# A change to a kernel

A Trainium2 kernel in Tile for eight cores. Each change is traced through the code before it is run; then its result is given, and at the end why.

## The inputs

From the reference program:

~~~python
D_MODEL = 1024
BATCH = 1
SEQ = 256
DEPTH = 2
GRID_W = 64
CTX_LEN = 256
GLA_HEADS = 4
GLA_DK = 32
GLA_DV = 64
GLA_GATE_RANK = 16
GLA_GATE_NORM = 16.0
GLA_CHUNK = 64
GQA_HEADS = 8
GQA_KV_HEADS = 2
GQA_GROUP = GQA_HEADS // GQA_KV_HEADS
GQA_HD = 64
DIFF_HEADS = 4
DIFF_QK = 32
DIFF_V = 64
ROPE_THETA = 10000.0
Q_BLOCK = 128
NORM_EPS = 1e-6
MIX_WIDTH = GLA_HEADS * GLA_DV + GQA_HEADS * GQA_HD + DIFF_HEADS * DIFF_V
IN_WIDTHS = (GLA_HEADS * GLA_DK, GLA_HEADS * GLA_DK, GLA_HEADS * GLA_DV, GLA_HEADS * GLA_DV,
             GLA_GATE_RANK, GLA_GATE_RANK,
             GQA_HEADS * GQA_HD, GQA_KV_HEADS * GQA_HD, GQA_KV_HEADS * GQA_HD,
             DIFF_HEADS * 2 * DIFF_QK, DIFF_HEADS * 2 * DIFF_QK, DIFF_HEADS * DIFF_V)
IN_WIDTH = sum(IN_WIDTHS)
D_FF = 2816
N_EXPERTS = 8
TOP_K = 2
D_FF_EXPERT = 3584
N_DENSE = (DEPTH + 1) // 2
N_MOE = DEPTH // 2
kernel_name = "hybrid_gla_gqa_diffattn_moe_dit_block"
~~~

## The kernel

This version passes the check below. Parts that the changes do not touch are left out, as marked.

~~~python
import math
import numpy as np
import concourse.bass as bass
from concourse import mybir
F32 = mybir.dt.float32
BF = mybir.dt.bfloat16
H16 = mybir.dt.float16
AF = mybir.ActivationFunctionType
OP = mybir.AluOpType
AX = mybir.AxisListType
ET = mybir.EngineType
GRP = [list(range(8))]
ALL = ("core_a", "core_b", "hbm")
EPS = 1e-6
CAP0 = 80
CAP = 96
KB = 1024
def input_shard_spec():
    return {
        "w_mod": (None, ALL, None),
        "ffn_gate": (None, None, ALL),
        "ffn_up": (None, None, ALL),
# ... lines 23 to 58 left out
def kernel(tc, ins, outs):
    nc = tc.nc
    V, S, G, PE, SP = nc.vector, nc.scalar, nc.gpsimd, nc.tensor, nc.sync
    from contextlib import ExitStack
    with ExitStack() as es:
        mem = es.enter_context(tc.sbuf_pool(name="mem", bufs=1))
        pp = es.enter_context(tc.psum_pool(name="pp", bufs=8))
        with tc.manual_schedule(engines={ET.PE, ET.Activation, ET.DVE, ET.SP}):
            _body(tc, nc, V, S, G, PE, SP, ins, outs, mem, pp)
def _body(tc, nc, V, S, G, PE, SP, ins, outs, mem, pp):
    cnt = [0]
    def T(name, shape, dt, off):
        assert off % 32 == 0, (name, off)
        n = 1
        for d in shape[1:]:
            n *= d
        nb = n * mybir.dt.size(dt)
        assert off + nb <= 208 * KB, (name, off, nb)
        return mem.tile(shape, dt, name=name, tag=name, offset=off)
    class Region:
        def __init__(self, lo, hi, *more):
            self.p, self.hi, self.more = lo, hi, list(more)
        def __call__(self, name, shape, dt):
            n = 1
            for d in shape[1:]:
                n *= d
            nb = (n * mybir.dt.size(dt) + 31) // 32 * 32
            while self.p + nb > self.hi and self.more:
                self.p, self.hi = self.more.pop(0)
            t = T(name, shape, dt, self.p)
            self.p += nb
            assert self.p <= self.hi, (name, self.p, self.hi)
            return t
    def ps(dt=F32):
        cnt[0] += 1
        return pp.tile([128, 512 if dt == F32 else 1024], dt, name=f"ps{cnt[0]}", tag="ps")
    def mm(out, lhsT, rhs, start=True, stop=True):
        return PE.matmul(out, lhsT, rhs, start=start, stop=stop)
    def warm(n, a=None, b=None):
        p = ps()
        for _ in range(n):
            mm(p[:], fg[:, 0, 0:128] if a is None else a, fu[:].rearrange("p k n -> p (k n)")[:, 0:512] if b is None else b)
    FR32 = mybir.dt.float32r
    def mmr(out, lhsT, rhs, start=True, stop=True):
        return PE.matmul(out, lhsT.bitcast(FR32), rhs.bitcast(FR32), start=start, stop=stop)
    def act(out, in_, f, **kw):
        return S.activation(out, in_, f, **kw)
    def bc(ap, axis, n):
        ap = ap.unsqueeze(axis)
        sh = list(ap.shape)
        sh[axis] = n
        return ap.broadcast_to(sh)
    def sync_after(dma, ins_):
        tc.add_manual_dep(dma.ins, ins_.ins.name, mybir.DependencyInfo(mybir.DependencyClass.Sync, mybir.DependencyReason.DATA), reason="pace loads")
    def bcast(out_ap, in_ap, pat, kind="rearrange", stream="x", **kw):
        with tc.collective(replica_groups=GRP, shared_outs=[out_ap], sems=1, stream=stream) as cc:
            (r,) = cc.sems
            inc = cc.remote_dma_broadcast_einops(out_ap, in_ap, remote_sem=r, **{kind: pat}, **kw)
            cc.wait_inc(r, inc, acquire=[out_ap])
# ... lines 118 to 122 left out
    MO = 36 * KB
    GS = 24 * KB
    x_d, ctx_d = ins["x"], ins["ctx"]
    def acopy(o, i):
        act(o, i, AF.Copy)
# ... lines 128 to 130 left out
    wm = [zA("wm0a", [128, 2048], BF), zA("wm0b", [128, 4096], BF), T("wm1", [128, 6144], BF, 60 * KB)]
# ... lines 132 to 135 left out
    NW = 544
# ... lines 137 to 140 left out
    HOFF = 108 * KB
    Hs = [T(f"H{l}", [128, 2, 8, 512], H16, HOFF) for l in range(2)]
    WT = [T("WT0", [128, 8, NW], BF, 132 * KB + 512), T("WT1", [128, 8, NW], BF, 124 * KB)]
# ... lines 144 to 165 left out
    triT = tabc[:, 0:128]
# ... lines 167 to 173 left out
    VA = per("VA", [128, 2], F32)
# ... lines 175 to 187 left out
    def vload(t, r0, n, src, c0=0, c1=128):
        SP.dma_start(out=t[r0:r0 + n, c0:c1], in_=src)
# ... lines 190 to 195 left out
    WCOL = [
# ... lines 197 to 201 left out
    def load_wt(l, i0, i1):
        wv = ins["w_in"][l].rearrange("(k p) n -> p k n", p=128)
        for i, (dst, src, n_) in enumerate(WCOL[i0:i1]):
            d = SP.dma_start(out=WT[l][:, :, dst:dst + n_], in_=wv[:, :, bass.ds(src, n_)])
            if i == 0:
                first = d
        return first
    def dup_wt(l):
        for dst in (288, 352):
            (G.tensor_copy if l else acopy)(WT[l][:, :, dst:dst + 32], WT[l][:, :, dst - 32:dst])
# ... lines 212 to 217 left out
    def small_loads():
        vload(vec2, 48, 8, ins["norm_f"][:].rearrange("(k p) -> k p", p=128))
        for r0, nm, c0, c1 in ((68, "gqa_q_norm", 0, 64), (70, "gqa_k_norm", 0, 64), (72, "diff_norm", 64, 128), (76, "gla_norm", 0, 32)):
            vload(vec2, r0, 2, ins[nm][:, :], c0, c1)
        for i, nm in enumerate(("diff_lam_q1", "diff_lam_k1", "diff_lam_q2", "diff_lam_k2")):
            SP.dma_start(out=lamr[0:1, i], in_=ins[nm][:, :].rearrange("l d -> (l d)").unsqueeze(0))
    def load_a2(l):
        a = a2b[l]
        SP.dma_start(out=a[0:16, 64:96], in_=ins["gla_a2_f"][l])
        SP.dma_start(out=a[16:32, 96:128], in_=ins["gla_a2_b"][l])
        SP.dma_start(out=a[32:33, 64:96], in_=ins["gla_ab_f"][l].unsqueeze(0))
        SP.dma_start(out=a[32:33, 96:128], in_=ins["gla_ab_b"][l].unsqueeze(0))
    def load_wo(l):
        return SP.dma_start(out=wo[l][:], in_=ins["w_out"][l].rearrange("(k p) n -> p k n", p=128))
    idb = per("idb", [128, 128], BF)
    idh = per("idh", [128, 128], H16)
    trib = per("trib", [128, 128], BF)
    ones = per("ones", [1, 128], F32)
    c64 = per("c64", [128, 64], F32)
# ... lines 237 to 240 left out
    def rsq(out, in_, r0=0, r1=128):
        act(out, in_, AF.Ln, bias=epst[r0:r1])
        act(out, out, AF.Exp, scale=-0.5)
    VT = per("VT", [128, 78], F32)
    BT = per("BT", [128, 96], F32)
    XB = {}
    MG = [per(f"MG{l}", [128, 48, 2], F32) for l in range(2)]
    Aa, Af = [None, None], [None, None]
    gf64 = per("gf64", [128, 8, 2], F32)
    mgr = Region(102 * KB, 108 * KB)
    def mod_mm(w, pm):
        for j in range(w.shape[1] // 128):
            mm(pm[:, 4 * j:4 * j + 4], w[:, 128 * j:128 * j + 128], cT[:])
        return pm
    def mod_x(l, j0, j1, pm):
        nj = j1 - j0
        mp = per(f"mp{l}{j0}", [128, nj, 2], F32)
        pmv = pm[:, 0:4 * nj].rearrange("p (b f) -> p b f", f=4)
        V.tensor_copy(mp[:], pmv[:, :, 0:2])
        last = V.tensor_tensor(mp[:], mp[:], pmv[:, :, 2:4], OP.add)
        mg = XB["mg", l, j0] = mgr(f"mg{l}{j0}", [128, 8, 2 * nj], F32)
        bcast(mg[:], mp[:].rearrange("p b w -> p (b w)"), "R p f -> S p R f", kind="repeat", stream="m")
        return last
    def mod_r(l, j0, j1):
        d = MG[l][:, j0:j1]
        V.tensor_reduce(d.rearrange("p b w -> p (b w)"), XB["mg", l, j0][:].rearrange("p r f -> p f r"), AX.X, OP.add)
        return V.tensor_tensor(d, d, bc(BT[:, 48 * l + j0:48 * l + j1], 2, 2), OP.add)
    def mod_a(l):
        a1 = per(f"Aa{l}", [128, 8, 2], F32)
        V.tensor_scalar(a1[:], MG[l][:, 8:16], 1.0, None, OP.add)
        V.tensor_tensor(a1[:], a1[:], bc(VT[:, 16 + 8 * l:24 + 8 * l], 2, 2), OP.mult)
        Aa[l] = a1
    def mod_f(l):
        a2 = per(f"Af{l}", [128, 8, 2], F32)
        V.tensor_scalar(a2[:], MG[l][:, 32:40], 1.0, None, OP.add)
        V.tensor_tensor(a2[:], a2[:], bc(VT[:, 32 + 8 * l:40 + 8 * l], 2, 2), OP.mult)
        Af[l] = a2
        if l == 0:
            V.tensor_scalar(gf64[:], MG[0][:, 40:48], 64.0, None, OP.mult)
# ... lines 280 to 284 left out
    XS_, CS_ = slice(0, 256), slice(256, 512)
    pm0 = mod_mm(wm[0], ps())
    mp0_i = mod_x(0, 0, 16, pm0)
    V.tensor_copy(idb[:], ident)
    V.tensor_copy(idh[:], ident)
    for a in a2b:
        G.tensor_copy(a[64:96, 32:64], ident[64:96, 64:96])
    for t_, sl in ((Kt, CS_), (Qt, CS_), (Kx, XS_), (Qx, XS_)):
# ... lines 293 to 305 left out
    PE.transpose(pv_[:, 0:128], vec[:], idb[:])
    warm(14, wm[0][:, 0:128], wm[0][:, 0:512])
    sync_after(load_wt(0, 0, 11), mp0_i)
    SP.dma_start(out=tab[:], in_=tab_d[:, 128:1024])
# ... lines 310 to 312 left out
    small_loads()
    SP.dma_start(out=wm[1][:], in_=ins["w_mod"][0, :, 2048:6144])
    SP.dma_start(out=tabc[:], in_=tab_d[:, 1024:1408])
    SP.dma_start(out=wm[2][:], in_=ins["w_mod"][1])
    load_a2(1)
    SP.dma_start(out=rtb[:], in_=ins["moe_router"][0].rearrange("(k p) e -> p k e", p=128))
# ... lines 319 to 330 left out
    def ssq(g):
        a, b = 2 * g, 2 * g + 1
        act(sqj[0][:], xr[:, a], AF.Square, scale=1.0 / 32, accum_out=ssx[:, a:a + 1])
        V.tensor_tensor_reduce(out=sqj[1][:], in0=xr[:, b], in1=xr[:, b], scale=1.0 / 1024, scalar=0.0, op0=OP.mult, op1=OP.add, accum_out=ssx[:, b:b + 1])
    def ssr(g):
        rsq(ssx[:, 2 * g:2 * g + 2], ssx[:, 2 * g:2 * g + 2])
    def xnorm(g, i):
        for t in (2 * g + i,):
            if t == 1:
                act(xn[t][:], xr[:, t], AF.Copy, scale=ssx[:, t:t + 1])
            else:
                V.tensor_scalar(xn[t][:], xr[:, t], ssx[:, t:t + 1], None, OP.mult)
    pts = {}
    def h0_pe(c2, g):
        pt = pts[c2, g] = ps()
        for ci in range(2):
            c = 2 * c2 + ci
            for t in range(2):
                PE.transpose(pt[:, 256 * ci + 128 * t:256 * ci + 128 * t + 128], xn[2 * g + t][:, 128 * c:128 * c + 128], ident)
    def h0_ev(c2, g):
        H = Hs[0]
        xt = xt_[c2]
        sl = slice(256 * g, 256 * g + 256)
        for ci in range(2):
            c = 2 * c2 + ci
            src = pts[c2, g][:, 256 * ci:256 * ci + 256]
            if g and c2 == 3:
                V.tensor_scalar(xt[:, ci], src, Aa[0][:, c, g:g + 1], MG[0][:, c, g:g + 1], OP.mult, OP.add)
            else:
                act(xt[:, ci], src, AF.Identity, bias=MG[0][:, c, g:g + 1], scale=Aa[0][:, c, g:g + 1])
        G.tensor_copy(H[:, 0, 2 * c2:2 * c2 + 2, sl], xt[:])
    def h0_lo(c2, g):
        H = Hs[0]
        xt = xt_[c2]
        sl = slice(256 * g, 256 * g + 256)
        cc_ = slice(2 * c2, 2 * c2 + 2)
        V.tensor_tensor(H[:, 1, cc_, sl], xt[:], H[:, 0, cc_, sl], OP.subtract)
# ... lines 368 to 373 left out
    xnorm(0, 1)
    mod_r(0, 0, 16)
    mod_a(0)
    for c2 in range(4):
# ... lines 378 to 382 left out
    def late_consts():
        pv2 = ps(BF)
        PE.transpose(pv2[:, 0:128], vec2[:], idb[:])
        V.tensor_copy(VT[:, 48:56], pv2[:, 48:56])
        V.tensor_copy(VT[:, 68:78], pv2[:, 68:78])
        V.memset(wcol[:, 0:2], 32 ** -0.5)
        V.memset(wcol[:, 2:4], 1.0)
        V.tensor_scalar(wcol[0:64, 0:2], VT[0:64, 68:70], 0.125, None, OP.mult)
        V.tensor_copy(wcol[0:64, 2:4], VT[0:64, 70:72])
        for l in range(2):
            V.tensor_scalar(dnw[:, l:l + 1], VT[:, 72 + l:73 + l], 1.0 - lam0[l], None, OP.mult)
    def own_x():
        pxo = ps(BF)
        for c in range(8):
            PE.transpose(pxo[:, 64 * c:64 * c + 64], xo[:, 128 * c:128 * c + 128], idb[0:64, 0:64])
        act(xT[:].rearrange("p c t -> p (c t)"), pxo[:, 0:512], AF.Copy)
    def lam():
        lamp = per("lamp", [1, 2, 64], F32)
        V.tensor_tensor(lamp[:], lamr[:, 0::2], lamr[:, 1::2], OP.mult)
        lams = per("lams", [1, 4], F32)
        V.tensor_reduce(lams[:], lamp[:].rearrange("o i (l d) -> o (i l) d", l=2), AX.X, OP.add)
        lame = per("lame", [1, 4], F32)
        act(lame[:], lams[:], AF.Exp)
        yield
        lamd = per("lamd", [1, 2], F32)
        V.tensor_tensor(lamd[:], lame[:, 2:4], lame[:, 0:2], OP.subtract)
        lamn = per("lamn", [1, 2], F32)
        for l in range(2):
            V.tensor_scalar(lamn[:, l:l + 1], lamd[:, l:l + 1], -lam0[l], None, OP.add)
        plam = ps()
        last = mm(plam[:, 0:2], ones[0:1, :], lamn[:])
        yield last
        V.tensor_copy(nlam[:], plam[:, 0:2])
        V.tensor_copy(trib[:], triT)
    stt_ = per("stt", [128, 12, 4], F32)
    ownR = [Region(26 * KB, 36 * KB), Region(132 * KB + 512, 141 * KB)]
    def mix(l):
        at = Region(AT0, KQ0, (KQ0 + 6 * KB, 208 * KB))
        n = f"_{l}"
        nq = 512 if l == 0 else 256
        nt = nq // 128
        W = WT[l]
        H = Hs[l]
        bP = [at(f"P{l}_{i}", [128, 512], H16) for i in range(4)]
        bT = [at(f"PT{l}_{i}", [128, 512], H16) for i in range(4)]
        bD = [at(f"D{l}_{i}", [128, 128], H16) for i in range(4)]
        sqk = at("sqk" + n, [64, 512], F32)
        sqq = at("sqq" + n, [64, nq], F32)
        K2 = at("K2" + n, [96, 256], F32)
        Q2 = at("Q2" + n, [96, 256], F32)
        va = at("va" + n, [128, 4, 160], H16)
        Lg = at("Lg" + n, [128, 512], F32)
        Ep = at("Ep" + n, [128, 512], F32)
        Em = at("Em" + n, [128, 512], F32)
        sc = at("sc" + n, [128, 512], F32)
        kd = at("kd" + n, [128, 512], F32)
        qd = at("qd" + n, [128, nq], F32)
        kr = at("kr" + n, [128, 4, 64], F32)
        vg = at("vg" + n, [128, 4, 32], F32)
        KV = at("KV" + n, [128, 8, 32], F32)
        dec = at("dec" + n, [128, 8], F32)
        At = at("At" + n, [128, 4, 128], H16)
        A2 = at("A2" + n, [128, 4, 128], H16)
        os_ = at("os" + n, [32, nq], F32)
        ng = nq // 256
        OG = at("OG" + n, [32, 8, 2, ng, 32], F32)
        def ogv(i, g):
            return OG[:, :, i, g]
        def tv(ap):
            return ap.rearrange("p (s t) -> p s t", t=32)
        OAs = [at(f"OA{g}" + n, [128, 256], F32) for g in range(nq // 256)]
        rcol = at("rcol" + n, [128, 4], F32)
        Bk, Bq, B2, B3 = ps(), ps(), ps(), ps()
        ALL_, XS, CS = slice(0, 512), slice(0, 256), slice(256, 512)
        QS = slice(0, nq)
        gp = {}
        def stat(j):
            return stt_[:, (8 if l else 0) + j]
        def projk(c, hl, cols=ALL_):
            i_ = mm(Bk[:, cols], W[:, c, 128:256], H[:, hl, c, cols], c == 0 and hl == 0, c == 7 and hl == 1)
            if cols == CS:
                XB.setdefault(("first", l), i_)
        def projq(c, hl, cols=QS):
            mm(Bq[:, cols], W[:, c, 0:128], H[:, hl, c, cols], c == 0 and hl == 0, c == 7 and hl == 1)
        def proj3(c, cols=ALL_):
            mm(B3[:, cols], W[:, c, 256:384], H[:, 0, c, cols], c == 0, c == 7)
        def vproj(tp):
            pvv = gp["v", tp] = ps()
            for t2 in range(2):
                t = 2 * tp + t2
                for c in range(8):
                    mm(pvv[:, 160 * t2:160 * t2 + 160], H[:, 0, c, 128 * t:128 * t + 128], W[:, c, 384:544], c == 0, c == 7)
        def vevac(tp):
            pvw = gp["v", tp][:, 0:320].rearrange("p (t n) -> p t n", t=2)
            act(va[:, 2 * tp:2 * tp + 2], pvw, AF.Copy)
            act(vg[:, 2 * tp:2 * tp + 2], pvw[:, :, 0:32], AF.Copy)
        def k_sq(sl):
            act(sqk[:, sl], Bk[0:64, sl], AF.Square)
        def k_ss(sl):
            if "pk" not in gp:
                gp["pk"] = ps()
            mmr(gp["pk"][0:64, sl], c64[0:64, 0:64], sqk[:, sl])
        def k_r(sl):
            rsq(Rk[0:64, sl], gp["pk"][0:64, sl], 0, 64)
        def k_t(sl):
            V.scalar_tensor_tensor(Kt[0:96, sl], Bk[0:96, sl], wcol[:, 2 + l:3 + l], Rk[:, sl], OP.mult, OP.mult)
        def k_rope_pe():
            gp["rk"] = ps()
            mm(gp["rk"][0:96, XS], perm[0:96, 0:96], Kt[0:96, XS])
        def k_rope():
            V.tensor_tensor(K2[:], Kt[0:96, XS], cosT[0:96], OP.mult)
            V.tensor_tensor(Kx[0:96], gp["rk"][0:96, XS], sinT[0:96], OP.mult)
            V.tensor_tensor(Kx[0:96], Kx[0:96], K2[:], OP.add)
        def q_t():
            act(Qt[0:96, QS], Bq[0:96, QS], AF.Copy, scale=wcol[:, l:l + 1])
            act(sqq[:, QS], Bq[0:64, QS], AF.Square)
        def q_rope_pe():
            gp["rq"] = ps()
            mm(gp["rq"][0:96, XS], perm[0:96, 0:96], Qt[0:96, XS])
        def q_pr():
            gp["pr"] = ps()
            for t in range(nt):
                mmr(gp["pr"][:, 2 * t:2 * t + 2], sqq[0:64, 128 * t:128 * t + 128], c64[0:64, 0:2])
        def q_rope():
            V.tensor_tensor(Q2[:], Qt[0:96, XS], cosT[0:96], OP.mult)
            V.tensor_tensor(Qx[0:96], gp["rq"][0:96, XS], sinT[0:96], OP.mult)
            V.tensor_tensor(Qx[0:96], Qx[0:96], Q2[:], OP.add)
        def q_r():
            rsq(rcol[:, 0:nt], gp["pr"][:, 0:2 * nt:2])
        def g_p4(sl):
            V.tensor_copy(p4[0:32, sl], Bk[96:128, sl])
            if sl.start < nq:
                V.tensor_copy(p4[64:96, sl], Bq[96:128, sl])
        def g_z(sl):
            mm(B2[:, sl], a2b[l][:], p4[:, sl])
        def g_ls(sl):
            act(Lg[:, sl], B2[:, sl], AF.Abs)
            act(Lg[:, sl], Lg[:, sl], AF.Exp, scale=-1.0)
            act(Lg[:, sl], Lg[:, sl], AF.Ln, bias=1.0)
        def g_mn(sl):
            V.scalar_tensor_tensor(Lg[:, sl], B2[:, sl], 0.0, Lg[:, sl], OP.min, OP.subtract)
        def scan_f(sl):
            V.tensor_tensor_scan(sc[64:96, sl], Em_c[64:96, sl], Lg[64:96, sl], 0.0, OP.mult, OP.add)
        def scan_b(sl):
            rv = slice(sl.stop - 1, sl.start - 1 if sl.start else None, -1)
            V.tensor_tensor_scan(sc[96:128, rv], Em_c[96:128, rv], Lg[96:128, rv], 0.0, OP.mult, OP.add)
        def decays(sl, q):
            act(Em[64:128, sl], sc[64:128, sl], AF.Exp, scale=-1.0 / 16)
            act(Ep[64:128, sl], sc[64:128, sl], AF.Exp, scale=1.0 / 16)
            if q:
                act(Ep[32:64, QS], Lg[32:64, QS], AF.Exp)
        def kdqd(sl, q):
            V.tensor_tensor(kd[64:128, sl], B3[64:128, sl], Em[64:128, sl], OP.mult)
            if q:
                V.scalar_tensor_tensor(qd[64:128, QS], B3[0:64, QS], 32 ** -0.5, Ep[64:128, QS], OP.mult, OP.mult)
            cs = slice(sl.start // 64, sl.stop // 64)
            V.tensor_copy(dec[64:96, cs], Ep[64:96, sl.start + 63:sl.stop:64])
            V.tensor_copy(dec[96:128, cs], Ep[96:128, sl.start:sl.stop:64])
        def kr_pe(sl):
            pkr = gp["kr"] = ps()
            for t in range(sl.start // 128, sl.stop // 128):
                PE.transpose(pkr[:, 64 * t:64 * t + 64], kd[64:128, 128 * t:128 * t + 128], ident[64:128, 64:128])
        def kr_ev(sl):
            t0, t1 = sl.start // 128, sl.stop // 128
            act(kr[:, t0:t1].rearrange("p t d -> p (t d)"), gp["kr"][:, 64 * t0:64 * t1], AF.Copy)
        def a_pe():
            AFp, ABp = gp["A"] = ps(), ps()
            for t in range(nt):
                c_ = slice(128 * t, 128 * t + 128)
                mm(AFp[:, c_], kd[64:96, c_], qd[64:96, c_])
                mm(ABp[:, c_], kd[96:128, c_], qd[96:128, c_])
        def a_ev():
            AFp, ABp = gp["A"]
            V.tensor_tensor(At[:, 0:nt], AFp[:, QS].rearrange("p (t c) -> p t c", t=nt), bc(mfT, 1, nt), OP.mult)
            V.tensor_tensor(A2[:, 0:nt], ABp[:, QS].rearrange("p (t c) -> p t c", t=nt), bc(mbT, 1, nt), OP.mult)
        def kv_pe(sl):
            kvf, kvb = gp["kv"] = ps(), ps()
            for ch in range(sl.start // 64, sl.stop // 64):
                t, hf = ch // 2, 64 * (ch % 2)
                dst = kvf if ch % 2 == 0 else kvb
                mm(dst[64:128, 64 * t:64 * t + 32], kr[hf:hf + 64, t, :], vg[hf:hf + 64, t, :])
        def kv_ev(sl):
            decb = bc(dec[64:128], 2, 32)
            t0, t1 = sl.start // 128, sl.stop // 128
            for i, kvp in enumerate(gp["kv"]):
                c_ = slice(2 * t0 + i, 2 * t1 + i - 1, 2)
                V.tensor_tensor(KV[64:128, c_], kvp[64:128, 64 * t0:64 * t1].rearrange("p (t e) -> p t e", e=64)[:, :, 0:32], decb[:, c_], OP.mult)
        def states():
            fo = [4, 5, 6, 7, 0, 1, 2, 3]
            bo = [7, 6, 5, 4, 3, 2, 1, 0]
            for i in range(7):
                for (E_, lo, hi, od) in ((V, 64, 96, fo), (V, 96, 128, bo)):
                    a, b = od[i], od[i + 1]
                    E_.scalar_tensor_tensor(St[lo:hi, b], St[lo:hi, a], dec[lo:hi, a:a + 1], KV[lo:hi, a], OP.mult, OP.add)
        def rs():
            V.tensor_tensor(Ep[32:64, QS], B2[32:64, QS], Ep[32:64, QS], OP.mult)
        def o_pe1():
            oT = gp["o"] = ps()
            for t in range(nt):
                c_ = slice(128 * t, 128 * t + 128)
                mm(oT[0:32, c_], va[:, t, 0:32], At[:, t, :], t == 0, False)
                mm(oT[0:32, c_], va[:, t, 0:32], A2[:, t, :], False, False)
        def o_pe2():
            for ch in range(nq // 64):
                c2 = slice(64 * ch, 64 * ch + 64)
                mm(gp["o"][0:32, c2], St[64:128, ch, :], qd[64:128, c2], False, ch == nq // 64 - 1)
        def o_ev():
            act(os_[:, QS], gp["o"][0:32, QS], AF.Square)
            for g in range(nq // 256):
                sl = slice(256 * g, 256 * g + 256)
                V.scalar_tensor_tensor(ogv(0, g), tv(gp["o"][0:32, sl]), VT[0:32, 76 + l:77 + l], tv(Ep[32:64, sl]), OP.mult, OP.mult)
        def o_ss():
            pss = ps()
            mmr(pss[0:32, QS], c64[0:32, 0:32], os_[:, QS])
            for g in range(nq // 256):
                act(ogv(1, g), tv(pss[0:32, 256 * g:256 * g + 256]), AF.Copy)
        def send_g():
            RB = ownR[0](f"RB{l}", [32, 8, 2 * ng * 32], F32)
            bcast(RB[:], OG[:].rearrange("p s i g t -> p s (i g t)"), "R p S f -> S p R f", stream="g")
            RBv = RB[:].rearrange("p r (i g t) -> p r i g t", i=2, g=ng)
            for g in range(ng):
                XB["RB", l, g] = RBv[:, :, :, g]
        oap = [None, None]
        sps, ptps = {}, {}
        def jg(j):
            return j // 4, (j // 2) % 2, j % 2
        def nk(j):
            return 256 if j >= 4 else 512
        def score(pr, halves=(0, 1)):
            g, qt, _ = jg(2 * pr)
            if 2 * pr not in sps:
                sps[2 * pr], sps[2 * pr + 1] = ps(), ps()
            s0, s1 = sps[2 * pr], sps[2 * pr + 1]
            if g == 0:
                q_ = slice(128 * qt, 128 * qt + 128)
                for (dst, ksrc, kc) in [((XS, Kx, XS), (CS, Kt, CS))[h_] for h_ in halves]:
                    for sp, r in ((s0, slice(0, 64)), (s1, slice(64, 128))):
                        mm(sp[:, dst], Qx[r, q_], ksrc[r, kc])
            else:
                q_ = slice(256 + 128 * qt, 384 + 128 * qt)
                for sp, r in ((s0, slice(0, 64)), (s1, slice(64, 128))):
                    mm(sp[:, XS], Qt[r, q_], Kt[r, CS])
        def rmax(j):
            g, qt, m = jg(j)
            st = stat(j)
            V.tensor_reduce(st[:, 0:1], sps[j][:, 0:nk(j)], AX.X, OP.max, negate=True)
            if m == 0:
                V.tensor_tensor(st[:, 0:1], st[:, 0:1], rcol[:, 2 * g + qt:2 * g + qt + 1], OP.mult)
        def expo(j):
            g, qt, m = jg(j)
            st = stat(j)
            kw = {"scale": rcol[:, 2 * g + qt:2 * g + qt + 1]} if m == 0 else {}
            act(bP[j % 4][:, 0:nk(j)], sps[j][:, 0:nk(j)], AF.Exp, bias=st[:, 0:1], accum_out=st[:, 2:3], **kw)
        def diag(j):
            st = stat(j)
            V.reciprocal(st[:, 3:4], st[:, 2:3])
            V.tensor_scalar(bD[j % 4][:], idh[:], st[:, 3:4], None, OP.mult)
        def transp(j):
            p = ptps[j] = ps()
            for kt in range(nk(j) // 128):
                mm(p[:, 128 * kt:128 * kt + 128], bP[j % 4][:, 128 * kt:128 * kt + 128], bD[j % 4][:])
        def evac(j):
            act(bT[j % 4][:, 0:nk(j)], ptps[j][:, 0:nk(j)], AF.Copy)
        def pvm(j):
            g, qt, m = jg(j)
            if oap[g] is None:
                oap[g] = ps()
            nkt = nk(j) // 128
            qc = slice(128 * qt, 128 * qt + 128)
            for kt in range(nkt):
                mm(oap[g][64 * m:64 * m + 64, qc], va[:, 2 * g + kt, 32 + 64 * m:96 + 64 * m], bT[j % 4][:, 128 * kt:128 * kt + 128], kt == 0, kt == nkt - 1)
        def send_a(g):
            V.tensor_copy(OAs[g][:], oap[g][:, 0:256])
            RA = XB["RA", l, g] = ownR[g](f"RA{l}{g}", [128, 8, 32], F32)
            bcast(RA[:], OAs[g][:].rearrange("p (s t) -> p s t", s=8), "R p S t -> S p R t", stream="xc"[g])
        if l == 0:
            lg_ = lam()
            def pr_(c2, cols):
                for hl in range(2):
                    for c in (2 * c2, 2 * c2 + 1):
                        projk(c, hl, cols)
                        projq(c, hl, cols)
            h0_ev(0, 0)
            ssr(1)
            xnorm(1, 0)
            h0_lo(0, 0)
            xnorm(1, 1)
            h0_ev(1, 0)
            h0_lo(1, 0)
            pr_(0, XS)
# ... lines 673 to 684 left out
            for c2 in range(4):
                h0_ev(c2, 1)
                h0_lo(c2, 1)
                if c2 == 3:
                    next(lg_)
                pr_(c2, CS)
            next(lg_)
            late_consts()
            k_sq(ALL_)
            act(sqq[:, QS], Bq[0:64, QS], AF.Square)
            g_p4(ALL_)
# ... lines 696 to 700 left out
            for c in range(2, 4):
                proj3(c)
            g_z(ALL_)
            g_ls(ALL_)
            k_t(ALL_)
            for c in range(4, 7):
                proj3(c)
            q_rope_pe()
            q_pr()
            proj3(7)
            k_rope_pe()
            vproj(0)
            q_rope()
            k_rope()
            g_mn(ALL_)
            scan_f(ALL_)
            scan_b(ALL_)
            score(0)
            for _ in lg_:
                pass
            q_r()
            own_x()
            vproj(1)
            vevac(0)
            score(1)
            vevac(1)
            decays(ALL_, False)
            rmax(0)
            expo(0)
            kdqd(ALL_, True)
            kr_pe(ALL_)
            rmax(1)
            kr_ev(ALL_)
            kv_pe(ALL_)
            expo(1)
            act(Ep[32:64, QS], Lg[32:64, QS], AF.Exp)
            rmax(2)
            diag(0)
            rmax(3)
            kv_ev(ALL_)
            a_pe()
            diag(1)
            transp(0)
            states()
            expo(2)
            transp(1)
            evac(0)
            a_ev()
            evac(1)
            expo(3)
            pmb = mod_mm(wm[1], ps())
            pvm(0)
            pvm(1)
            diag(2)
            diag(3)
            rs()
            transp(2)
            transp(3)
            o_pe1()
            o_pe2()
            evac(2)
            evac(3)
            mod_x(0, 16, 48, pmb)
            o_ev()
            o_ss()
            score(2)
            pvm(2)
            pvm(3)
            send_g()
            rmax(4)
            expo(4)
            rmax(5)
            expo(5)
            score(3)
            send_a(0)
            XB["lamd"] = mod_r(0, 16, 48)
            diag(4)
            diag(5)
            rmax(6)
            expo(6)
            transp(4)
            transp(5)
            def ctx_tail():
                rmax(7)
                expo(7)
                evac(4)
                evac(5)
                yield
                diag(6)
                diag(7)
                transp(6)
                transp(7)
                pvm(4)
                pvm(5)
                evac(6)
                evac(7)
                yield
                pvm(6)
                pvm(7)
                send_a(1)
                yield
            return ctx_tail
        else:
            def pk_(sl):
                for c in range(8):
                    for hl in range(2):
                        projk(c, hl, sl)
            def p3_(sl):
                for c in range(8):
                    proj3(c, sl)
            def layer1(fo1):
                def step():
                    next(fo1, None)
                for c in range(8):
                    for hl in range(2):
                        projq(c, hl)
                step()
                moe_load(2, after=XB["pf", 1], part=(0,))
                step()
                q_t()
                pk_(XS)
                q_rope_pe()
                step()
                step()
                q_pr()
                g_p4(XS)
                k_sq(XS)
                g_z(XS)
                p3_(XS)
                k_ss(XS)
                q_rope()
                q_r()
                k_r(XS)
                g_ls(XS)
                vproj(0)
                k_t(XS)
                g_mn(XS)
                k_rope_pe()
                vevac(0)
                k_rope()
                scan_f(XS)
                scan_b(XS)
                pk_(CS)
                g_p4(CS)
                k_sq(CS)
                p3_(CS)
                k_ss(CS)
                k_r(CS)
                decays(XS, True)
                k_t(CS)
                score(0, (0,))
                g_z(CS)
                score(0, (1,))
                g_ls(CS)
                kdqd(XS, True)
                g_mn(CS)
                kr_pe(XS)
                score(1)
                scan_f(CS)
                scan_b(CS)
                kr_ev(XS)
                rmax(0)
                expo(0)
                rmax(1)
                decays(CS, False)
                expo(1)
                kdqd(CS, False)
                vproj(1)
                kr_pe(CS)
                a_pe()
                diag(0)
                diag(1)
                kr_ev(CS)
                vevac(1)
                rmax(2)
                expo(2)
                kv_pe(XS)
                kv_ev(XS)
                rmax(3)
                expo(3)
                kv_pe(CS)
                kv_ev(CS)
                a_ev()
                transp(0)
                transp(1)
                evac(0)
                evac(1)
                o_pe1()
                states()
                diag(2)
                diag(3)
                rs()
                transp(2)
                transp(3)
                evac(2)
                evac(3)
                o_pe2()
                o_ev()
                pvm(0)
                pvm(1)
                o_ss()
                send_g()
                pvm(2)
                pvm(3)
                send_a(0)
                warm(5, wgs[0][:, 0, 0:128], wgs[1][:, 0])
            return layer1
    def rr(*gens):
        gens = [g for g in gens]
        while gens:
            for g in list(gens):
                try:
                    next(g)
                except StopIteration:
                    gens.remove(g)
    X1 = {}
    NV = {}
    def wout(l, g, xin):
        own = ownR[g]
        RA, RB = XB["RA", l, g], XB["RB", l, g]
        n = f"{l}{g}"
        cat = own("cat" + n, [128, 8, 32], H16)
        ssp = own("ssp" + n, [32, 4, 32], F32)
        dd = own("dd" + n, [128, 4, 32], F32)
        dq_ = own("dq" + n, [128, 4, 32], F32)
        XB["dd", l, g] = V.scalar_tensor_tensor(dd[64:128], RA[64:128, 1::2], nlam[64:128, l:l + 1], RA[64:128, 0::2], OP.mult, OP.add)
        act(dq_[64:128], dd[64:128], AF.Square)
        V.tensor_tensor(ssp[:], RB[:, 0::2, 1], RB[:, 1::2, 1], OP.add)
        yield
        pd = ps()
        XB["pd", l] = mmr(pd[64:128, 0:128], c64[64:128, 0:64], dq_[64:128].rearrange("p h t -> p (h t)"))
        V.tensor_copy(cat[0:64, 2:6], RA[0:64, 0::2])
        V.tensor_copy(cat[64:128, 2:6], RA[0:64, 1::2])
        rsq(ssp[:], ssp[:], 0, 32)
        yield
        rsq(dq_[64:128].rearrange("p h t -> p (h t)"), pd[64:128, 0:128], 64, 128)
        for j in range(4):
            V.tensor_tensor(cat[32 * j:32 * j + 32, 0:2], RB[:, j::4, 0], ssp[:, j // 2::2], OP.mult)
        yield
        for j in range(2):
            V.scalar_tensor_tensor(cat[64 * j:64 * j + 64, 6:8], dd[64:128, j::2], dnw[64:128, l:l + 1], dq_[64:128, j::2], OP.mult, OP.mult)
        py = ps()
        ko = [2, 3, 4, 5, 0, 1, 6, 7]
        for kk in ko:
            for c in range(8):
                mm(py[:, 32 * c:32 * c + 32], wo[l][:, kk, 128 * c:128 * c + 128], cat[:, kk], kk == ko[0] and c == 0, kk == ko[-1] and c == 7)
        if l:
            warm(4, wgs[0][:, 0, 0:128], wgs[1][:, 0])
        yield
        X1[l, g] = resid(xin, py, MG[l][:, 16:24, g], f"x{l}1_{g}")
        yield
    def resid(xin, psrc, gate, name, reg=None):
        x1 = x01[int(name[-1])] if name[:3] == "x01" else (reg or per)(name, [128, 8, 32], F32)
        V.tensor_tensor(x1[:], psrc[:, 0:256].rearrange("p (c t) -> p c t", c=8), bc(gate, 2, 32), OP.mult)
        V.tensor_tensor(x1[:], x1[:], xin, OP.add)
        return x1
    def norm_mod(x1, A_, B_, name, reg, out16=None):
        v = reg(name, [128, 8, 32], F32)
# ... lines 959 to 962 left out
        NV[name], NV[name + "u"] = v, u
        yield
        V.tensor_reduce(r1[:], v[:].rearrange("p c t -> p t c"), AX.X, OP.add)
        p = ps()
        mmr(p[:, 0:32], c1k[:], r1[:])
        yield
        rsq(r1[:], p[:, 0:32])
        yield
        if B_ is None:
            V.tensor_tensor(out16 if out16 is not None else v[:], u[:], bc(r1[:], 1, 8), OP.mult)
            return
        w = reg(name + "w", [128, 8, 32], F32) if name == "v2" else u
        V.tensor_tensor(w[:], u[:], bc(r1[:], 1, 8), OP.mult)
# ... lines 976 to 981 left out
    FP = [fb(f"FP{g}", [128, 8, 8, 32], H16) for g in (1, 0)][::-1]
    FR = [(fb, fb1)[g](f"FR{g}", [128, 8, 256], H16) for g in range(2)]
# ... lines 984 to 986 left out
    def ffn_in(g):
        own = ownR[g]
        h2 = own(f"h2{g}", [128, 256], H16)
        yield from norm_mod(X1[0, g], Af[0][:, :, g], MG[0][:, 24:32, g], f"v0{g}", own, h2[:].rearrange("p (c t) -> p c t", c=8))
        bcast(H2[g][:].rearrange("p r c t -> p r (c t)"), h2[:], "R p f -> S p R f", kind="repeat", stream="xc"[g])
    PGS = {}
    def ffn_up_mm(g):
        pgs = {}
        for b in range(3):
            m = 128 if b < 2 else 96
            for nm, w in (("g", fg), ("u", fu)):
                if b != 1:
                    pgs[nm, b] = ps()
                p = pgs[nm, b - b % 2]
                sl = slice(256 * (b % 2), 256 * (b % 2) + 256)
                for c in range(8):
                    i_ = mm(p[0:m, sl], w[:, c, 128 * b:128 * b + m], H2[g][:, :, c, :], c == 0, c == 7)
                    PGS.setdefault(("first", g), i_)
                    if c % 4 == 3:
                        yield
        PGS[g] = pgs
    def ffn_act(g):
        pgs = PGS[g]
        for b, m, k in ((0, 128, 2), (2, 96, 1)):
            act(sg[g][0:m, b:b + k].rearrange("p b t -> p (b t)"), pgs["g", b][0:m, 0:256 * k], AF.Silu)
            XB["am", g] = V.scalar_tensor_tensor(am[g][0:m, b:b + k].rearrange("p b t -> p (b t)"), pgs["u", b][0:m, 0:256 * k], 1.0 / 64, sg[g][0:m, b:b + k].rearrange("p b t -> p (b t)"), OP.mult, OP.mult)
    def ffn_down_(g):
        for c2 in range(4):
# ... lines 1015 to 1023 left out
            else:
                V.tensor_copy(FP[g][:, :, 2 * c2:2 * c2 + 2], src)
            yield
        bcast(FR[g][:], FP[g][:].rearrange("p s c t -> p s (c t)"), "R p S f -> S p R f", stream="xc"[g])
    X2 = {}
    def ffn_out(g):
        pf = ps()
        for k in range(8):
            XB["pf", g] = mm(pf[:, 0:256], idh[:], FR[g][:, k], k == 0, k == 7)
        X2[g] = resid(X1[0, g][:], pf, gf64[:, :, g], f"x2_{g}")
        own = (fb, fb1)[g]
        hp = own(f"hp{g}", [128, 2, 8, 32], H16)
        yield from norm_mod(X2[g], Aa[1][:, :, g], MG[1][:, 0:8, g], f"v1{g}", own)
        v = NV[f"v1{g}"]
        act(hp[:, 0], v[:], AF.Copy)
        V.tensor_tensor(hp[:, 1], v[:], hp[:, 0], OP.subtract)
        H = Hs[1]
        Hv = H[:].rearrange("p h c (g r t) -> p g (h c) r t", g=2, r=8)[:, g]
        hv = hp[:].rearrange("p h c t -> p (h c) t")
        with tc.collective(replica_groups=GRP, shared_outs=[H[:, :, :, 256 * g:256 * g + 256]], sems=1, stream="xc"[g]) as cc:
            (r,) = cc.sems
            inc = 0
            for h in range(2):
                fs = slice(8 * h, 8 * h + 8)
                inc += cc.remote_dma_broadcast_einops(Hv[:, fs], hv[:, fs], remote_sem=r, repeat="R p f t -> S p f R t")
            cc.wait_inc(r, inc, acquire=[H[:, :, :, 256 * g:256 * g + 256]])
    wgs, wus, wds = [], [], []
    for gi in range(7):
        o = MO + gi * GS
        wgs.append(T(f"mg_{gi}", [128, 8, 512], BF, o))
        wus.append(T(f"mu_{gi}", [128, 8, 512], BF, o + 8 * KB))
        wds.append(T(f"md_{gi}", [128, 4, 1024], BF, o + 16 * KB))
    def moe_load(gi, after=None, part=(0, 1, 2)):
        cs = slice(512 * gi, 512 * gi + 512)
        pr = [(wgs[gi], ins["moe_gate"][0, 0][:, cs]), (wus[gi], ins["moe_up"][0, 0][:, cs]), (wds[gi], ins["moe_down"][0, 0][cs, :])]
        for i in part:
            d = SP.dma_start(out=pr[i][0][:], in_=pr[i][1].rearrange("(k p) n -> p k n", p=128))
            if after is not None:
                sync_after(d, after)
                after = None
    def seq(*gs):
        for g in gs:
            yield from g
    ctx_tail = mix(0)()
    moe_load(0, after=XB["lamd"], part=(0,))
    def lag(n):
        for _ in range(n):
            yield
    def late():
        yield
        yield
        mod_f(0)
        yield
        yield
        pm1 = mod_mm(wm[2], ps())
        yield from lag(5)
        mod_x(1, 0, 48, pm1)
    rr(seq(wout(0, 0, xT[:, :, 0:32]), ffn_in(0), lag(4), ffn_up_mm(0)), late(), seq(ctx_tail, lag(6), wout(0, 1, xT[:, :, 32:64]), ffn_in(1)))
    S.preload_act_table_set("silu_and_others")
    ffn_act(0)
    rr(ffn_down_(0))
    mod_r(1, 0, 48)
    mod_a(1)
    mod_f(1)
    rtf = per("rtf", [128, 8, 8], F32)
    V.tensor_copy(rtf[:], rtb[:])
    Bb = per("Bb", [128, 8, 32], F32)
    V.tensor_copy(Bb[:], bc(MG[1][:, 24:32, 0], 2, 32))
    brt = per("brt", [32, 8], F32)
    moe_load(0, after=PGS["first", 0], part=(1, 2))
    moe_load(1, after=XB["am", 0], part=(0,))
    fo0 = ffn_out(0)
    rr(ffn_up_mm(1), seq(lag(9), (next(fo0) for _ in range(1))))
    moe_load(1, after=XB["pf", 0], part=(1, 2))
    next(fo0)
    ffn_act(1)
    S.preload_act_table_set("natural_log_exp_and_others")
    next(fo0)
    rr(ffn_down_(1), fo0)
    pbr = ps()
    for c in range(8):
        mm(pbr[0:32, 0:8], Bb[:, c], rtf[:, c], c == 0, c == 7)
    V.tensor_copy(brt[:], pbr[0:32, 0:8])
    warm(6)
    ownR[0] = Region(26 * KB, 36 * KB)
    mix(1)(ffn_out(1))
    sync_after(load_wo(1), XB[("first", 1)])
    moe_load(2, part=(1, 2))
    moe_load(3, part=(0, 1))
    rr(wout(1, 0, X2[0][:]))
    moe_load(3, after=XB["pd", 1], part=(2,))
    moe_load(4, part=(0,))
    x3 = X1[1, 0]
    mo = Region(180 * KB, 204 * KB)
    h3 = mo("h3", [128, 8, 32], H16)
    HR = mo("HR", [32, 1024], H16)
    CW = mo("CW", [32, 8], F32)
    lg = mo("lg", [32, 8], F32)
    l8 = mo("l8", [32, 8], F32)
    le = mo("le", [32, 8], F32)
    lt = per("lt", [32, 4], F32)
    CE = mo("CE", [128, 2, 8], F32)
    HS = T("HS", [128, 2, 1024], H16, db0)
    def router():
        pl = ps()
        u, v = NV["v2u"], NV["v2"]
        for c in range(8):
            mm(pl[0:32, 8:9], v[:, c], c1k[:, 0:1], c == 0, False)
        for c in range(8):
            mm(pl[0:32, 0:8], u[:, c], rtf[:, c], False, c == 7)
        yield
        rsq(lt[:, 3:4], pl[0:32, 8:9], 0, 32)
        V.scalar_tensor_tensor(lg[:], pl[0:32, 0:8], lt[:, 3:4], brt[:], OP.mult, OP.add)
        yield
        V.max(l8[:], lg[:])
        V.tensor_scalar(lt[:, 0:1], l8[:, 0:1], -1.0, None, OP.mult)
# ... lines 1140 to 1155 left out
    for h in range(2):
        ph = ps(H16)
        phs.append(ph)
        for c in range(4):
            PE.transpose(ph[0:32, 128 * c:128 * c + 128], h3[:, 4 * h + c], idh[:])
    next(ro, None)
    act(HR[:, 0:512], phs[0][0:32, 0:512], AF.Copy)
    V.tensor_copy(HR[:, 512:1024], phs[1][0:32, 0:512])
    bcast(HS[:], HR[:], "R (p a) f -> S (R p) a f", kind="repeat", stream="x", sizes={"a": 2, "p": 16})
    S.preload_act_table_set("silu_and_others")
    warm(5, wgs[0][:, 0, 0:128], wgs[1][:, 0])
    ce = per("ce", [128, 2], F32)
    mk = per("mk", [128, 2], F32)
# ... lines 1169 to 1173 left out
    pq = ps()
    mm(pq[:, 0:1], trib[:], mkb[:, 0:1])
    mm(pq[:, 1:2], trib[:], mkb[:, 1:2], True, False)
    mm(pq[:, 1:2], oneb[:], mkb[:, 0:1], False, True)
    mm(pq[:, 2:3], oneb[:], mkb[:, 0:1], True, False)
    mm(pq[:, 2:3], oneb[:], mkb[:, 1:2], False, True)
    pos = per("pos", [128, 2], F32)
    cnti = per("cnti", [1, 1], mybir.dt.int32)
# ... lines 1182 to 1187 left out
    ST = mr("ST", [CAP, 8, 16, 2], BF)
# ... lines 1189 to 1191 left out
    OT = [fin(f"OT{h}", [128, 4 * CAP], BF) for h in range(2)]
    OR = [fin(f"OR{h}", [CAP, 512], BF) for h in range(2)]
    EP = [T(f"EP{h}", [128, 8, 4, 32], BF, db0 + 4128 + 2048 * h) for h in range(2)]
    ER = [T(f"ER{h}", [128, 8, 128], BF, dx0 + 2048 * h) for h in range(2)]
    def gather(base):
# ... lines 1197 to 1215 left out
        for a in range(2):
            PE.transpose(pst[0:n, 128 * a:128 * a + 128], selc[:, a, 0:n], idh[:])
        V.tensor_copy(ST[0:n].rearrange("k r p a -> k a r p"), pst[0:n, 0:256].rearrange("k (a r p) -> k a r p", a=2, r=8))
        return i_
    def experts(n, first):
        po = [ps(), ps()]
        def down(gi):
            am_ = amm[gi % 2]
            for h in range(2):
                for b in range(4):
                    for c in range(4):
                        mm(po[h][:, n * c:n * c + n], wds[gi][:, b, 512 * h + 128 * c:512 * h + 128 * c + 128], am_[:, n * b:n * b + n], gi == 0 and b == 0 and c == 0, gi == 6 and b == 3 and c == 3)
# ... lines 1228 to 1265 left out
    moe_load(4, after=sel_i, part=(1, 2))
    for gi in range(5, 7):
        moe_load(gi)
    with tc.If(cntv <= CAP0) as few:
        experts(CAP0, True)
    with few.Else():
        experts(CAP, True)
        with tc.If(cntv > CAP):
            for base in (CAP, 2 * CAP):
                gather(base)
                experts(min(CAP, 256 - base), False)
    fin = Region(MO, MO + 40 * KB)
    S.preload_act_table_set("natural_log_exp_and_others")
    warm(8, idb[:], wds[6][:, 0, 0:512])
    pe_ = ps()
    for h in range(2):
# ... lines 1282 to 1292 left out
    for h in range(2):
        cs = slice(512 * h, 512 * h + 512)
        zr = fin(f"zr{h}", [32, 512], BF)
        ZO = fin(f"ZO{h}", [128, 2, 512], BF)
# ... lines 1297 to 1306 left out
~~~

## The check

Each version is built for the chip and then run in the instruction-level simulator with its race detector on. The run must end, and the outputs must be finite and agree with the reference within bounds. A version can fail by a data race, a semaphore race, a deadlock, NaN or inf, wrong values, a read of memory that it has not written, or a refusal by the build. The simulator fills memory that was never written with NaN and refuses most reads of bytes that still belong to an earlier tile. Tile gives a tile its slot at its first write; tiles of one tag take their slots in the order in which the code first writes them, while other ready work may be reordered; a deadlock over slots is found when the kernel is built.

## Change 1, to the kernel above

~~~diff
--- before.py
+++ after.py
@@ -413,7 +413,6 @@
         last = mm(plam[:, 0:2], ones[0:1, :], lamn[:])
         yield last
         V.tensor_copy(nlam[:], plam[:, 0:2])
-        V.tensor_copy(trib[:], triT)
     stt_ = per("stt", [128, 12, 4], F32)
     ownR = [Region(26 * KB, 36 * KB), Region(132 * KB + 512, 141 * KB)]
     def mix(l):
@@ -636,7 +635,7 @@
         def diag(j):
             st = stat(j)
             V.reciprocal(st[:, 3:4], st[:, 2:3])
-            V.tensor_scalar(bD[j % 4][:], idh[:], st[:, 3:4], None, OP.mult)
+            return V.tensor_scalar(bD[j % 4][:], idh[:], st[:, 3:4], None, OP.mult)
         def transp(j):
             p = ptps[j] = ps()
             for kt in range(nk(j) // 128):
@@ -733,48 +732,47 @@
             kr_ev(ALL_)
             kv_pe(ALL_)
             expo(1)
+            a_pe()
             act(Ep[32:64, QS], Lg[32:64, QS], AF.Exp)
             rmax(2)
+            rmax(3)
             diag(0)
-            rmax(3)
+            diag(1)
+            expo(2)
+            expo(3)
+            transp(0)
+            transp(1)
+            a_ev()
             kv_ev(ALL_)
-            a_pe()
-            diag(1)
-            transp(0)
+            evac(0)
+            evac(1)
+            o_pe1()
             states()
-            expo(2)
-            transp(1)
-            evac(0)
-            a_ev()
-            evac(1)
-            expo(3)
-            pmb = mod_mm(wm[1], ps())
             pvm(0)
             pvm(1)
+            score(2)
             diag(2)
             diag(3)
             rs()
+            o_pe2()
             transp(2)
             transp(3)
-            o_pe1()
-            o_pe2()
             evac(2)
             evac(3)
-            mod_x(0, 16, 48, pmb)
             o_ev()
             o_ss()
-            score(2)
             pvm(2)
             pvm(3)
             send_g()
+            send_a(0)
+            pmb = mod_mm(wm[1], ps())
+            mod_x(0, 16, 48, pmb)
             rmax(4)
             expo(4)
             rmax(5)
             expo(5)
             score(3)
-            send_a(0)
-            XB["lamd"] = mod_r(0, 16, 48)
-            diag(4)
+            XB["lamd"] = diag(4)
             diag(5)
             rmax(6)
             expo(6)
@@ -1072,11 +1070,14 @@
     def late():
         yield
         yield
+        yield
+        yield
+        mod_r(0, 16, 48)
         mod_f(0)
         yield
         yield
         pm1 = mod_mm(wm[2], ps())
-        yield from lag(5)
+        yield from lag(4)
         mod_x(1, 0, 48, pm1)
     rr(seq(wout(0, 0, xT[:, :, 0:32]), ffn_in(0), lag(4), ffn_up_mm(0)), late(), seq(ctx_tail, lag(6), wout(0, 1, xT[:, :, 32:64]), ffn_in(1)))
     S.preload_act_table_set("silu_and_others")
@@ -1087,6 +1088,7 @@
     mod_f(1)
     rtf = per("rtf", [128, 8, 8], F32)
     V.tensor_copy(rtf[:], rtb[:])
+    V.tensor_copy(trib[:], triT)
     Bb = per("Bb", [128, 8, 32], F32)
     V.tensor_copy(Bb[:], bc(MG[1][:, 24:32, 0], 2, 32))
     brt = per("brt", [32, 8], F32)
~~~

### Trace

1. The diff in order, no judgement yet.
 - `lam`: the copy of `triT` into `trib` is removed.
 - `diag` returns its second DVE instruction.
 - `mix(0)`: `a_pe`, `rmax(3)`, `diag`, `expo`, `transp`, `a_ev`, `o_pe1`, `score(2)`, `send_a(0)` and `mod_mm`/`mod_x` are reordered, touching PSUM tag `ps`, `bP`, `bD`, `bT`. `mod_r(0, 16, 48)` goes, and `XB["lamd"]` becomes `diag(4)`.
 - `late`: two more `yield`s, then `mod_r(0, 16, 48)` before `mod_f(0)`; `lag(5)` becomes `lag(4)`.
 - After `mod_f(1)`: the `trib` copy is added.

2. `trib`: is it written before it is read? The first printed reader is `mm(pq[:, 0:1], trib[:], mkb[:, 0:1])`, in the routing part after layer 1. The new copy stands before `mix(1)`. Its source is `tabc[:, 0:128]`. No printed line between the old and the new place writes `tabc`. Order holds.

3. `XB["lamd"]`: `sync_after(d, after)` uses `ins_.ins.name`. `diag` now returns a `V.tensor_scalar` result, the same kind that `mod_r` gave. The DMA goes to `wgs[0]` at 36 to 44 KB and now waits on `diag(4)`. The anchor is valid.

4. PSUM slots, eight of them: can the new order deadlock?
 - At `kr_pe`: B2, s0 to s3 and kr make 6; `kv_pe` makes 8.
 - `a_pe` needs two more. s0 is freed by `expo(0)` and kr by `kr_ev`, both earlier on ACT and dependent only on earlier PE work.
 - `transp(0)` takes the slot freed by `expo(1)`. `transp(1)` needs s2, freed by `expo(2)`, which needs only `rmax(2)`, and that precedes `diag(0)` on DVE.
 - `o_pe1` takes s3's slot after `expo(3)`.
 - After `a_ev`, `kv_ev`, `evac(0)` and `evac(1)`: B2, o, oap0, s4, s5, t2, t3 make 7, and `pss` the eighth. `mod_mm` reuses slots freed by `rs`, `o_ev` and the evacuations.
 - At the end s4 to s7, pm, t4, t5 make 7.
 No cycle appears.

5. Accumulation: `o_pe1` opens its group at `t == 0`, and `pvm(0)` and `score(2)` run before `o_pe2`. Does their `start=True` clear its bits? The Trainium skill's PSUM page limits the clear to the bank written × its quadrants. These tiles are separate one-bank tiles, so the group in `gp["o"]` survives.

6. Buffers: `expo(2)` and `expo(3)` write `bP[2]` and `bP[3]`; `expo(4)` writes `bP[0]`, which `transp(0)` read earlier. `kv_ev` still precedes `states`, and `states` precedes `o_pe2`. `score(2)` reads `Qt` and `Kt` columns 256 to 511, complete before. `send_a(0)` follows `pvm(2)` and `pvm(3)`. These hold.

7. `MG[0]` columns 16 to 47: who reads them first now? Earlier only `mod_r(0, 0, 16)` writes, covering 0 to 15. `wout` ends in `resid(xin, py, MG[l][:, 16:24, g], ...)`, reading 16 to 23. The writer is now inside `late`, so the rounds of `rr` decide.
 - `rr` calls `next` once per generator per round, in list order: `seq(wout(0, 0, ...), ...)`, then `late()`, then the `ctx_tail` chain.
 - `wout(0, 0)`: round 1 ends after `ssp`; round 2 after `rsq(ssp[:], ...)`; round 3 after the `cat[..., 0:2]` loop; round 4 after the `py` matmuls. Round 5 runs `resid`.
 - `late`: rounds 1 to 4 stop at the four `yield`s. Round 5 runs `mod_r(0, 16, 48)`, then `mod_f(0)`.
 In round 5 `wout` goes first. So `V.tensor_tensor(x1[:], psrc..., bc(gate, 2, 32), OP.mult)` is written before the `V.tensor_reduce` that first fills `MG[0][:, 16:48]`.

8. Could reordering save it? Both are DVE instructions, and DVE is in `manual_schedule`, so they keep code order. Tile tracks the later write as a write after a read. It cannot turn the read into one that waits for a later writer. `MG` comes from `per`, and no printed line fills its columns 16 to 47 beforehand.

9. Consequence: the gate is NaN fill, so `X1[0, 0]` is NaN in all its columns. `ffn_in(0)` normalises it and broadcasts it to all cores, so the output follows. The other `late` readers are in order: `Af[0]` is set in round 5 and first needed in round 6 or later, and `gf64` later still. `wout(0, 1)` starts far later.

10. Weighing: one fault, certain on every schedule, from a one-turn slip in the generator interleaving. It is a read of unwritten SBUF within an already allocated tile, so it should show as NaN from the fill (E), with the unwritten-read label (G) the near alternative. No earlier deadlock or build fault was found.

Verdict before the run: it produces NaN or inf (chance of passing: 4 in 100).

### Result

The version read memory that it had not written, or went out of bounds.

~~~text
concourse.bass_interp.WorkerFailure: Worker process crashed during simulation: 1 (exit code 1), 2 (exit code 1), 3 (exit code 1), 5 (exit code 1), 6 (exit code 1), 7 (exit code 1), 8 (exit code 1)
Worker 1 raised RuntimeError: Attempt to read data for sbuf tensor MG0_182 (id: 52) accessed memory that's uninitialized
(The other workers' errors are in this exception's `raised`, and on stderr.)
~~~

## Trying a fix

Step 7 found it: worker 1's `MG0_182` (id 52) is `MG[0]`, whose columns 16 to 23 `resid` reads in round 5, ahead of `mod_r(0, 16, 48)`. The repair must write them before `resid` reads them; moving one `yield` keeps both the deferral and the place of `mod_mm(wm[2], ps())`.

~~~diff
--- before.py
+++ after.py
@@ -1072,7 +1072,7 @@
         yield
         yield
-        yield
         mod_r(0, 16, 48)
         mod_f(0)
+        yield
         yield
         yield
~~~

Three turns now precede `mod_r(0, 16, 48)`, so it and `mod_f(0)` run in round 4 and `resid` reads in round 5, both on DVE in code order. `mod_mm(wm[2], ps())` stays in round 7 and `mod_x(1, 0, 48, pm1)` in round 11, so the order of PSUM tiles is that of a version that built. The remaining risk is a later fault, in left-out lines or in the moved `trib` copy, that this read hid. Chance of passing: 88 in 100.

The patched version was refused by the build.

~~~text
[INTERNAL_ERROR] [NCC_INLA001] Unhandled exception with message: === BIR verification failed ===
Reason: Instruction output is consumed by FP32r matmult I-577 but is not rounded to FP32r
Instruction: I-569
Opcode: Activation
Instruction Source: (Activation: I-569)Source Kernel "test_kernel:timed_kernel"File "kernel.py",line 105
~~~

### A second try, on top of the first

The unwritten `MG[0]` read is no longer reported, and a build refusal shows instead. Line 105 is the body of `act`. Activation I-569 writes an operand of FP32r matmult I-577. Only `mmr` makes such matmults: it reads F32 tiles through `bitcast(FR32)`, which relabels bits and rounds nothing. `act` writes `sqk`, `sqq`, `os_` and `dq_` as F32 before `mmr` reads them; the message does not say which pair it means. The repair must leave no FP32r matmult with an unrounded operand. Reading the tiles as the F32 they are, in `mmr` itself, covers every pair, including operands written on left-out lines.

~~~diff
--- before.py
+++ after.py
@@ -101,5 +101,5 @@
     FR32 = mybir.dt.float32r
     def mmr(out, lhsT, rhs, start=True, stop=True):
-        return PE.matmul(out, lhsT.bitcast(FR32), rhs.bitcast(FR32), start=start, stop=stop)
+        return PE.matmul(out, lhsT, rhs, start=start, stop=stop)
     def act(out, in_, f, **kw):
         return S.activation(out, in_, f, **kw)
~~~

No FP32r matmult is left, so the refusing rule has nothing to match. The kernel already multiplies F32 tiles in `a_pe` and `kv_pe`, and the widest output here is 512 columns, one bank. Buffers, waits and code order stay as patched, and nothing loses precision. The risks are a left-out operand of another dtype and a fault of the reordering that the refusal hid, such as a race or a wrong value. Chance of passing: 77 in 100.

The patched version passed the check.

The pass confirms the one-turn move together with the edit of `mmr`; neither edit was seen to pass alone, and the patched version was not run on a chip. Both cure rather than quiet, and the deferral stays. Given up is FP32r in every `mmr`, though the message named one pair; rounding at the writer was untried.

## Why change 1 failed

In a round shared by two generators, the one listed first in `rr` writes its instructions first, and DVE, being in `manual_schedule`, keeps that order; the Trainium skill's PSUM page calls the VectorE queue strict FIFO. Before the change `mix(0)` did this `mod_r` ahead of `rr`, so no turn count mattered. On a chip the multiply would take whatever bytes lay there as the gate.

The build's refusal after the first try has its own rule, which its message states: the output of an Activation that an FP32r matmult consumes must be rounded to FP32r. A `bitcast` of an F32 tile in `mmr` rounds nothing. With the tiles read as F32 the rule has nothing to apply to. The kernel before the change passed with the same `mmr` and the same `act`, so the printed lines do not show why that form was accepted there and refused here, nor whether change 1 brought it about.

The trace in hindsight. The predicted cause was right, though the symptom was not: the run stopped at the read. Step 7 decided it, with the round 5 count for both generators and `wout` ahead of `late`.

Step 10 is false where it says "it should show as NaN from the fill": the simulator refused the read. Step 9's "the output follows" was therefore never reached. Step 10's "one fault" is in doubt: the FP32r refusal came up once the read was mended, on lines that neither change 1 nor the first try touches, and the trace does not weigh it.

Step 6 is false in "`score(2)` reads `Qt` and `Kt` columns 256 to 511": for `Qt` it is 256 to 383, since `qt` is 0; the finding is unaffected. Its "complete before" rests on left-out lines for `Qt`: no printed line that `mix(0)` runs fills `Qt` from `Bq`.

Step 4 is false in "dependent only on earlier PE work": `expo(0)` also takes its bias from `rmax(0)` on DVE; that stands earlier too, so the finding is unaffected. Its slot counts recount correctly, and the pass of the patched version, which keeps the new order of `mix(0)`, bears out that there is no deadlock.

To carry over. When a write is moved into one of several generators driven in turn by a round-robin, count the yields of writer and reader and use the list order to see which runs first in a shared round.
